# A change to a kernel

A Trainium2 kernel in raw Bass. Each change is traced through the code before it is run; then its result is given, and at the end why.

## The inputs

From the reference program:

~~~python
D_MODEL = 1024
BATCH = 1
SEQ = 512
DEPTH = 2
GRID_W = 64
CTX_LEN = 256
N_MIXERS = 2
N_A_LAYERS = (DEPTH + 1) // 2
N_B_LAYERS = DEPTH // 2
CHUNK = 64
EPS = 1e-6
N_MOD = 6
A_HEADS = 8
A_DK = D_MODEL // 16
A_DV = D_MODEL // 8
A_PROJ = 2 * A_HEADS * A_DK + 2 * A_HEADS * A_DV + 4 * A_HEADS
CONV_W = 5
B_HEADS = 8
B_DK = D_MODEL // B_HEADS
B_DV = D_MODEL // B_HEADS
B_PROJ = 2 * B_HEADS * B_DK + 2 * B_HEADS * B_DV
ROPE_BASE = 10000.0
N_EXPERTS = 16
EXPERT_FF = D_MODEL
CAPACITY_FACTOR = 2
DEPTH_2 = 1
MIX_WIDTH = D_MODEL
DA_HEADS = 4
DA_QK_DIM = 64
DA_V_DIM = 2 * DA_QK_DIM
DA_WIDTH = DA_HEADS * DA_V_DIM
GLA_HEADS = 4
GLA_V_DIM = 64
GLA_K_DIM = GLA_V_DIM // 2
GLA_WIDTH = GLA_HEADS * GLA_V_DIM
GLA_GATE_RANK = 16
GLA_GATE_NORM = 16.0
GLA_CHUNK = 64
POOL_WINDOWS = (2, 4, 8, 16)
POOL_GROUPS = 4
POOL_WIDTH = MIX_WIDTH - DA_WIDTH - GLA_WIDTH
POOL_GROUP_DIM = POOL_WIDTH // POOL_GROUPS
DA_Q_COLS = DA_HEADS * 2 * DA_QK_DIM
DA_V_COLS = DA_WIDTH
def setup_inputs(seed=0):
    out = dict(first_inputs(seed))
    for name, value in second_inputs(seed + 1).items():
        if name != "x":
            out[name + "_2"] = value
    return out
def setup_inputs(seed=0):
    import zlib
    import numpy as np
    out = dict(_drawn_inputs(seed))
    spreads = {}
    factors = {'norm_mix_g': 4.553,
     'norm_ffn_g': 4.888,
     'mlstm_conv_b': 8.0,
     'mlstm_igate_b': 8.0,
     'mlstm_head_norm_g': 5.833,
     'ret_group_norm_g': 8.0,
     'lambda_vecs_2': 5.166,
     'gla_gate_b_2': 5.596}
    for name, (base, spread) in spreads.items():
        noise = np.random.default_rng([zlib.crc32(name.encode()), seed]).standard_normal(out[name].shape)
        drawn = base * np.exp(spread * noise) if base else spread * noise
        out[name] = jnp.asarray(drawn.astype(out[name].dtype))
    for name, factor in factors.items():
        out[name] = (out[name] * factor).astype(out[name].dtype)
    return out
~~~

## The kernel

This version passes the check below. Parts that the changes do not touch are left out, as marked.

~~~python
from contextlib import ExitStack
import numpy as np
import concourse.bass as bass
from concourse import mybir
F32 = mybir.dt.float32
U32 = mybir.dt.uint32
ACT = mybir.ActivationFunctionType
ALU = mybir.AluOpType
AX_X = mybir.AxisListType.X
P = 128
D = 1024
KT = D // P
# ... lines 13 to 22 left out
EXPERTS = 16
CAP_LAT, CAP_CTX = 2 * LAT // EXPERTS, 2 * CTX // EXPERTS
GROUP = 32
# ... lines 26 to 79 left out
        self.mod = sb("mod", [P, DEPTH, 2, N_MOD * KT, 1])
        self.gain = sb("gain", [P, DEPTH, 2, 2, KT, 1])
        self.cond = sb("cond", [P, KT, 32])
        self.ident = sb("ident", [P, P])
        self.ones = sb("ones", [P, P])
    def col(self, name, n=0):
        return self.vec[:, VEC_AT[name] + n, :]
# ... lines 87 to 89 left out
def square_sums(ctx, nc, K, name, parts, ready, sq=None, pairs=False):
    if sq is None:
        sq = ctx.enter_context(nc.sbuf_tensor(f"{name}_sq", [P, 2, TOK], F32))
    def squares(act, sig, c=None):
# ... lines 94 to 104 left out
        step = Steps(pool, sig["sq_summed"])
# ... lines 106 to 117 left out
        for w, _, _ in layers:
# ... lines 119 to 123 left out
        self.sig = Signals(nc, name)
# ... lines 125 to 127 left out
    def place(self, g):
        layer = max(n for n in range(len(self.layers)) if self.first[n] <= g)
        return layer, g - self.first[layer]
# ... lines 131 to 133 left out
        _, kt, cols = self.layers[self.at]
# ... lines 135 to 143 left out
    def wait(self, eng, c):
        g = self.first[self.at] + c
        eng.wait_ge(self.landed[g % self.SLOTS], 16 * (g // self.SLOTS + 1))
# ... lines 147 to 154 left out
        self.K, self.dram, self.sig, self.parts = K, dram, sig, parts
        self.w = sb("ada_w", [P, KT, D])
        self.row = sb("ada_row", [P, D // 4])
        self.ps, self.ps_t = pb("ada_ps", [P, 512]), pb("ada_pst", [P, 512])
    def products(self, pe, n, landed):
        sig = self.sig
# ... lines 161 to 175 left out
        sig, K = self.sig, self.K
        layer, part = self.parts[n]
        dve.wait_ge(sig["ada_turned"], n + 1)
        turned = self.ps_t[:, 0:2 * P].rearrange("p (b c r) -> p c b r", b=2, c=4)
# ... lines 180 to 195 left out
    def __init__(self, nc, ctx, K, dram, sig, name, parts, room=None, rooms=None):
        sb = lambda n, s: ctx.enter_context(nc.sbuf_tensor(f"{name}_{n}", s, F32))
        self.K, self.dram, self.sig, self.parts = K, dram, sig, parts
        self.rooms = rooms or [(sb("ada_w", [P, 2, D])[:] if room is None else room).rearrange("p q (c n) -> p q c n", c=4)]
        self.row = sb("ada_row", [P, D // 4])
        self.bank = bank = ctx.enter_context(nc.psum_tensor(f"{name}_ada_ps", [P, 512], F32))
        self.ps, self.ps_t = bank[:, 0:256], bank[:, 256:512]
# ... lines 203 to 206 left out
        layer, part = self.parts[m // self.PIECES]
# ... lines 208 to 211 left out
        sig = self.sig
# ... lines 213 to 234 left out
        self.K, self.dram, self.sig, self.rooms = K, dram, Signals(nc, "late"), (sixth, last)
# ... lines 236 to 242 left out
        self.row, self.ps, self.ps_t = row, bank[:, 0:256], bank[:, 256:512]
    def tensor(self, pe):
        sig = self.sig
# ... lines 246 to 260 left out
        K = self.K
        dve.wait_ge(self.sig["turned"], 1)
        turned = self.ps_t.rearrange("p (b c r) -> p c b r", b=2, c=4)
# ... lines 264 to 268 left out
    sig = Signals(nc, "first")
# ... lines 270 to 328 left out
def seven(nc, K, dram, name, feed, rhs, sums, evacuate, make=True, by_token=False, mods=(), room=None, on_scalar=None,
          after=None, beside=None, limit=None, norm=None):
    _, kt, cols = feed.layers[feed.at]
    pair = by_token or cols == P
    half, hk = rhs.shape[2] // 2, kt // 2
    width = cols if pair else cols // 2
    groups = feed.chunks() // (2 if pair else 1)
    per = half // P if by_token else 1
    items = [(g, t) for g in range(groups) for t in range(per)]
    N = width if by_token else half
    sig = Signals(nc, name)
# ... lines 340 to 355 left out
    with ExitStack() as ctx:
        S = ctx.enter_context(nc.sbuf_tensor(f"{name}_s", [P, 2, 3, hk, width], F32))
        keep = ctx.enter_context(nc.sbuf_tensor(f"{name}_keep", [P, 4, N], F32))
        first, fifth, U, V = (keep[:, n] for n in range(4))
        ps = ctx.enter_context(nc.psum_tensor(f"{name}_ps", [P, 7, 512], F32))
        side = SideModulations(nc, ctx, K, dram, sig, name, mods, room) if mods else None
        bank = lambda c, n: ps[:, 6 if n == 3 else 3 * (c % 2) + n, 0:N]
# ... lines 363 to 539 left out
    for room, n, half in rooms:
# ... lines 541 to 561 left out
    def __init__(self, K, segments, gain, shift, given=False, late=None):
        self.K, self.segments, self.gain, self.shift, self.given, self.late = K, segments, gain, shift, given, late
        self.tiles = segments[-1][1] // P
    def begin(self, nc, ctx, sig, name, ps, columns):
        self.sig, self.ps, self.columns = sig, ps, columns
# ... lines 567 to 569 left out
    def wait(self, eng, k):
        eng.wait_ge(self.sig["normed"], k + 1)
    def tensor(self, pe):
        K, sig = self.K, self.sig
# ... lines 574 to 584 left out
        K, sig = self.K, self.sig
        if not self.given:
            act.wait_ge(sig["norm_summed"], 1)
            act.activation(self.root[:, 0:self.tiles], self.columns[:, 0:self.tiles], ACT.Sqrt, bias=K.col("eps"),
                           scale=1.0 / D).then_inc(sig["norm_root"], 1)
# ... lines 590 to 600 left out
        K, sig, n = self.K, self.sig, self.tiles
# ... lines 602 to 621 left out
        self.K, self.once = K, once
    def begin(self, nc, ctx, sig, name, ps, columns):
        self.sig, self.ps = sig, ps
# ... lines 625 to 627 left out
    def wait(self, eng, k):
        eng.wait_ge(self.sig["normed"], k + 1)
# ... lines 630 to 635 left out
        K, sig = self.K, self.sig
# ... lines 637 to 641 left out
        K, sig = self.K, self.sig
# ... lines 643 to 658 left out
def modulated_norm(K, layer, part, segments, given=False, late=None):
# ... lines 660 to 665 left out
def add_gated(K, layer, part):
    def evacuate(dve, step, n, a, b, psum, extra):
        cuts = [a] + [LAT] * (a < LAT < b) + [b]
        for a0, b0 in zip(cuts, cuts[1:]):
            gate = K.mod[:, layer, int(a0 >= LAT), (3 * part + 2) * KT + n, :]
            xv = K.x[:, n, a0:b0]
# ... lines 672 to 688 left out
GATE, UP, DOWN = 0, 1, 2
def route(nc, K, dram, layer, nt, streams, router, router_landed, sorting, sorting_landed, ids, shift_rows, first_gather,
# ... lines 691 to 693 left out
    sig = Signals(nc, name)
    with ExitStack() as ctx:
# ... lines 696 to 703 left out
        R = first_row[-1]
        G = sum(n for _, n in copies) // 2
# ... lines 706 to 709 left out
        place = sb("place", [R, 2 * 8])
# ... lines 711 to 713 left out
        table = sb("table", [P, 1])
# ... lines 715 to 719 left out
        turned = [ps[:, 0:G * EXPERTS].rearrange("p (g e) -> p g e", e=EXPERTS) for ps in (ps_l, ps_c)]
# ... lines 721 to 728 left out
        units = [(tt, half) for tt in range(nt) for half in range(2)]
        with nc.Block(no_gpsimd_drain=True) as block:
# ... lines 731 to 738 left out
            def _(pe):
# ... lines 740 to 761 left out
                def turn_h(u):
                    tt, half = units[u]
                    pe.wait_ge(sig["gained"], 4 * half + 4)
# ... lines 765 to 778 left out
                for r in range(len(streams)):
                    for k in range(KT):
                        q, half = k // 2, k % 2
# ... lines 782 to 784 left out
                for n in range(2):
# ... lines 786 to 788 left out
                    mm.then_inc(sig["turned"], 1)
            @block.scalar
            def _(act):
# ... lines 792 to 797 left out
                act.activation(root[:], columns, ACT.Sqrt, bias=K.col("eps"), scale=1.0 / D).then_inc(sig["root"], 1)
# ... lines 799 to 805 left out
                for u, (tt, half) in enumerate(units):
                    act.wait_ge(sig["h_turned"], u + 1)
                    act.activation(h_tok[:, tt, half * 512:(half + 1) * 512], ps_t[:, u % 4], ACT.Copy,
                                   scale=root[:, tt:tt + 1]).then_inc(sig["h_copied"], 1)
                    if half:
                        act.wait_ge(sig["h_copied"], u + 1)
                        act.dma_start(by_rows("h_rows")[:, tt], h_tok[:, tt]).then_inc(sig["h_stored"], 16)
            @block.gpsimd
            def _(pool):
                pool.wait_ge(sig["h_stored"], 16 * nt)
                pool.wait_ge(sig["ids"], len(streams))
                first_gather(pool)
            @block.vector
            def _(dve):
# ... lines 820 to 828 left out
                dve.tensor_copy(offset[:, 0:len(streams)], offset_ps).then_inc(sig["offset_out"], 1)
# ... lines 830 to 868 left out
                dve.tensor_tensor(lists[:, 0], spread(place), mine, ALU.mult).then_inc(sig["lists"], 1)
                dve.tensor_tensor(lists[:, 1], spread(best), mine, ALU.mult).then_inc(sig["lists"], 1)
                dve.wait_ge(sig["turned"], 1)
# ... lines 872 to 876 left out
                dve.tensor_copy(ids["place"][:, :, :, 0], turned[0])
                dve.wait_ge(sig["turned"], 2)
# ... lines 879 to 886 left out
class Experts:
    BESIDE = (((), (0, 1, 2), (3, 4, 11), (5, 6, 12)), ((0, 1, 2, 3, 4, 5, 6, 18), (10,), (11,), (12,)))
    def __init__(self, nc, K, dram, layer, room, slots):
        self.layer, self.room, self.SLOTS, self.dram = layer, room, slots, dram
        self.sig = Signals(nc, f"moe{layer}")
# ... lines 892 to 906 left out
        self.first_chunk = {what: 4 * n for n, what in enumerate(order)}
# ... lines 908 to 910 left out
    def home(self, n):
        at = self.slot(n)
        return self.homes[at] if at < self.SLOTS else self.guests[at - self.SLOTS]
    def wait(self, pe, n):
        pe.wait_ge(self.landed[self.slot(n)], 16 if n < self.AHEAD else 16 * ((n - self.AHEAD) // self.SLOTS + 2))
# ... lines 916 to 933 left out
def experts_stage(nc, K, dram, layer, segments, W):
    nt = LT if len(segments) == 1 else TT
    both = nt == TT
    ns = CAP_LAT + (CAP_CTX if both else 0)
    G = ns // GROUP
    name = f"moe{layer}"
    streams = [(0, LT, 0, CAP_LAT)] + ([(LT, TT, CAP_LAT, ns)] if both else [])
    h_rows = dram[f"h_rows{layer}"]
    QUARTER = D // 4
    LAST, LATE = EXPERTS - 1, EXPERTS - 2
    first_chunk = W.first_chunk
    used_up = lambda e, part: first_chunk[e, part] + 4
    with ExitStack() as ctx:
# ... lines 947 to 949 left out
        place = sb("place", [P, G, EXPERTS, 1])
        for n in range(len(W.homes), W.SLOTS):
            W.homes.append(sb(f"slot_{n}", [P, 2, D])[:])
        sig = W.sig
# ... lines 954 to 967 left out
        with ExitStack() as sub:
            sbs = lambda n, s: sub.enter_context(nc.sbuf_tensor(f"{name}_{n}", s, F32))
            xs = sbs("xs", [P, 2, G, QUARTER])
            silu, hid, hid_t = sbs("silu", [P, G, QUARTER]), sbs("hid", [P, G, QUARTER]), sbs("hid_t", [P, G, QUARTER])
            y = sbs("y", [P, G, QUARTER]) if both else None
            count = sbs("count", [P, LAT])
            alone_y = (tail[:, G * QUARTER:3 * G * QUARTER].rearrange("p (a g n) -> p a g n", a=2, g=G) if both else
                       sbs("alone_y", [P, 2, G, QUARTER]))
            last_y = alone_y[:, LAST % 2]
            onehot = sbs("onehot", [P, 2, G, LAT])
            sq = W.room[:, 0:4 * D].rearrange("p (n t) -> p n t", t=LAT)
            table = sbs("table", [P, 1])
            weigh = sbs("weigh", [P, KT, GROUP])
            ps = sub.enter_context(nc.psum_tensor(f"{name}_ps", [P, 8, 512], F32))
            sums_by_token = ps[:, 6, 0:GROUP * nt].rearrange("p (t n) -> p t n", n=GROUP)
            kept_sums = sbs("kept_sums", [P, len(streams) * P])
            acc_tok = K.h[:].rearrange("p k t -> p (k t)")[:, 0:nt * D].rearrange("p (t c) -> p t c", c=D)
            lat_ps = lambda part: ps[:, 2 * part]
            ctx_ps = lambda part: ps[:, 2 * part + 1, 0:QUARTER]
            def group_ps(part, g):
                return ps[:, 2 * part, g * QUARTER:(g + 1) * QUARTER] if g < 2 else ctx_ps(part)
            def product(pe, e, part, chunks=range(4), groups=range(G)):
                for c in chunks:
                    n = first_chunk[e, part] + c
                    W.wait(pe, n)
                    weights = W.home(n)
                    if len(weights.shape) == 3:
                        weights = weights.rearrange("p m (q c) -> p m q c", q=4)
                    for m in range(2):
                        k = 2 * c + m
                        for g in groups:
                            turned = hid_t[:, g] if part == DOWN else xs[:, e % 2, g]
                            for q in range(4):
                                mm = pe.matmul(group_ps(part, g)[32 * q:32 * q + 32], turned[:, k * GROUP:(k + 1) * GROUP],
                                               weights[:, m, q],
                                               start=(k == 0 and g != 1), stop=(k == KT - 1), skip_group_check=True)
# ... lines 1004 to 1016 stand in the diff
                    sp.dma_start(count[:], dram["count"]).then_inc(sig["count"], 16)
                    for n in range(W.AHEAD, len(W.source)):
                        last_user = n - W.AHEAD if n < W.AHEAD + W.SLOTS else n - W.SLOTS
                        sp.wait_ge(sig["w_used"], last_user + 1)
                        W.load(sp, n)
                @block.gpsimd
                def _(pool):
                    def add_up(e):
                        if e == 0:
                            pool.wait_ge(sig["zeroed"], 16)
                        pool.wait_ge(sig["y"], e + 1)
                        if e >= 1:
                            pool.wait_ge(sig["added"], 16 * G * e)
                        acc = dram[f"acc{layer}"]
                        for g in range(G):
                            pool.indirect_dma_start(out=acc, out_offset=bass.IndirectOffsetOnAxis(rows_id[:, g, e:e + 1], 0),
                                                    in_=y[:, g], in_offset=None, compute_op=ALU.add).then_inc(sig["added"], 16)
                    for e in range(LAST):
                        pool.wait_ge(sig["xs"], G + e)
# ... lines 1036 to 1081 stand in the diff
                        pe.wait_ge(sig["xs"], g + 1)
                        product(pe, 0, GATE, range(1), (g,))
                    product(pe, 0, GATE, range(1, 4))
                    for e in range(LAST):
                        if e >= 1:
                            pe.wait_ge(sig["hid"], e)
                        product(pe, e, UP)
                        if not both and e >= 1:
                            pe.wait_ge(sig["onehot"], G * e)
                            pe.wait_ge(sig["y"], e)
                            add_alone(e - 1, batches[0])
                        pe.wait_ge(sig["xs"], G + e + 1)
                        pe.wait_ge(sig["silu"], e + 1)
                        product(pe, e + 1, GATE)
                        if not both and e >= 1:
                            add_alone(e - 1, batches[1])
                        pe.wait_ge(sig["hid_t"], e + 1)
                        if e >= 1:
# ... lines 1100 to 1126 stand in the diff
                    mm.then_inc(sig["sums_turned"], 1)
                @block.scalar
                def _(act):
                    def gate(e):
                        act.wait_ge(sig["w_used"], used_up(e, GATE))
                        if e >= 1:
                            act.wait_ge(sig["hid"], e)
                        ins = act.activation(silu[:, 0:2].rearrange("p g c -> p (g c)"), lat_ps(GATE), ACT.Silu)
                        if both:
                            ins = act.activation(silu[:, 2], ctx_ps(GATE), ACT.Silu)
                        ins.then_inc(sig["silu"], 1)
                    gate(0)
                    for e in range(LAST):
                        gate(e + 1)
                        if not both:
# ... lines 1142 to 1161 stand in the diff
                        ins = act.activation(kept_sums[0:rows, r * P:(r + 1) * P], ps[0:rows, 7, r * P:(r + 1) * P], ACT.Copy)
                    ins.then_inc(sig["sums_kept"], 1)
                    act.wait_ge(sig["sums_turned"], 1)
                    act.activation(K.total[:, 0:nt, 0], sums_by_token[:, :, 0], ACT.Sqrt, bias=K.col("eps"),
                                   scale=1.0 / D).then_inc(sig["root"], 1)
                @block.vector
                def _(dve):
                    def fill_onehot(e):
# ... lines 1170 to 1180 stand in the diff
                        if batch[0] == 0 and at:
# ... lines 1182 to 1188 stand in the diff
                    def turn_first():
                        for g in range(G):
                            dve.wait_ge(sig[f"first_rows_{g}"], 16)
                            shift_and_wait(rows[:, g], shift_rows[:, g // 2])
                            dve.transpose(xs[:, 0, g], rows[:, g]).then_inc(sig["xs"], 1)
                    def turn_rows(e):
                        dve.wait_ge(sig["gathered"], 16 * G * e)
                        shift_and_wait(rows[:, 0:2], shift_rows[:, 0:1].to_broadcast([P, 2, QUARTER]))
                        if both:
                            shift_and_wait(rows[:, 2], shift_rows[:, 1])
                        if e >= 2:
                            dve.wait_ge(sig["w_used"], used_up(e - 2, UP))
# ... lines 1201 to 1203 left out
                    dve.memset(weigh[:], 1.0).then_inc(sig["weigh"], 1)
                    if not both:
                        dve.wait_ge(sig["weigh"], 1)
                        dve.tensor_tensor(weigh[:, :, 1], K.cols("final_g", KT), K.cols("final_g", KT),
                                          ALU.mult).then_inc(sig["weigh"], 1)
# ... lines 1209 to 1219 stand in the diff
                                                silu[:, 0:2].rearrange("p g c -> p (g c)"), lat_ps(UP), ALU.mult)
                        if both:
                            ins = dve.tensor_tensor(hid[:, 2], silu[:, 2], ctx_ps(UP), ALU.mult)
                        ins.then_inc(sig["hid"], 1)
                        dve.wait_ge(sig["hid"], e + 1)
# ... lines 1225 to 1240 stand in the diff
                            for g in range(G):
# ... lines 1242 to 1257 stand in the diff
                    dve.reciprocal(K.total[:, 0:nt, 0], K.total[:, 0:nt, 0])
        sig.release()
ORDER = ([4, 5, 0, 1, 2, 3], [5, 4, 3, 2, 1, 0])
def in_sequence(t, d, seg):
    rows = slice(32 * d, 32 * d + HEADS)
# ... lines 1263 to 1265 left out
def mlstm_gates(nc, ctx, K, dram, w, landed, gate_rows, gate_tok, v, chunks):
    R = 32 + HEADS
    sb = lambda n, s: ctx.enter_context(nc.sbuf_tensor(f"gates_{n}", s, F32))
    E = chunks["E"]
    ig, fg, ya, yb, yc, lf, zero = (E[0:R, n // 2, n % 2] for n in range(7))
    weights = chunks["W"][1][0:R]
    top_in, decay = sb("top_in", [R, TT]), sb("decay", [R, TT])
    ps = ctx.enter_context(nc.psum_tensor("gates_ps", [P, 1024], F32))
    ps_t = ctx.enter_context(nc.psum_tensor("gates_pst", [P, 2, 512], F32))
    turned = [ps_t[:, n, 0:m * TT * R].rearrange("p (u r) -> p u r", r=R) for n, m in ((0, 2), (1, 1))]
# ... lines 1276 to 1284 left out
    def turn(pe, sig):
        pe.wait_ge(sig["m_exp"], 1)
        for n, u, rows in ((0, 0, gate_rows[:, 0]), (0, 1, gate_rows[:, 2]), (1, 0, weights[:, 1])):
            for tt in range(TT):
                mm = pe.transpose(turned[n][:, u * TT + tt], rows[:, tt * P:(tt + 1) * P], K.ident[0:R, 0:R])
        mm.then_inc(sig["turned"], 1)
# ... lines 1291 to 1298 left out
    def chain(dve, step, sig):
# ... lines 1300 to 1311 left out
        F, g, G = ya, yb, yc
# ... lines 1313 to 1334 left out
    def keep_turned(dve, sig):
        dve.wait_ge(sig["turned"], 1)
        dve.tensor_copy(gate_tok[:, 0:2 * TT], turned[0])
        dve.tensor_copy(gate_tok[:, 2 * TT:3 * TT], turned[1])
    def store(pool, sig):
        pool.wait_ge(sig["m_exp"], 1)
        for d in range(2):
            rows, to = slice(32 * d, 32 * d + HEADS), slice(d * HEADS, (d + 1) * HEADS)
            pool.dma_start(dram["top_scratch"][to], gate_rows[rows, 1]).then_inc(sig["stored"], 16)
            pool.dma_start(dram["weight_scratch"][to], weights[rows, 0]).then_inc(sig["stored"], 16)
# ... lines 1345 to 1355 left out
def mlstm_values(nc, K, dram, feed, qk, v, o, gate_rows, gate_tok, gate_w, gate_w_landed, chunks, o_slots):
    _, kt, cols = feed.layers[feed.at]
    pairs = feed.chunks() * TT // 2
    BUFFERS = 3
    sig = Signals(nc, "v")
# ... lines 1361 to 1365 left out
    with ExitStack() as ctx:
# ... lines 1367 to 1369 left out
        ps = ctx.enter_context(nc.psum_tensor("v_ps", [P, 3, 512], F32))
        product = lambda u: ps[:, u % BUFFERS].rearrange("p (m n) -> p m n", m=2)
        with nc.Block() as block:
            @block.sync
            def _(sp):
# ... lines 1375 to 1383 left out
                sp.wait_ge(sig["turned"], 1)
# ... lines 1385 to 1393 left out
            def _(pe):
                gates["logits"](pe, sig)
                for u in range(pairs):
                    c, m = divmod(2 * u, TT)
                    feed.wait(pe, c)
# ... lines 1399 to 1412 left out
            def _(act):
                gates["exponential"](act, sig)
                for u in range(pairs):
                    c, m = divmod(2 * u, TT)
                    act.wait_ge(sig["pair_done"], u + 1)
                    act.activation(v[:, m:m + 2, 2 * c:2 * c + 2, 0:DV], product(u).rearrange("p m (h c) -> p m h c", h=2),
                                   ACT.Copy).then_inc(sig["psum_free"], 1)
# ... lines 1420 to 1444 left out
def convolve(K, qk, conv, dve, sig, c, before=0):
# ... lines 1446 to 1469 left out
    sig = chunks["sig"]
# ... lines 1471 to 1482 left out
    sig, E = chunks["sig"], chunks["E"]
# ... lines 1484 to 1489 left out
def scale_q(dve, chunks, qk, p):
    sig, W = chunks["sig"], chunks["W"]
# ... lines 1492 to 1495 left out
def mlstm_attention(nc, K, dram, qk, v, o, gate_room, gate_tok, feed, o_slots, chunks):
    sig, E, W, decay = (chunks[n] for n in ("sig", "E", "W", "decay"))
# ... lines 1498 to 1500 left out
    place = [[ORDER[d].index(t) for t in range(TT)] for d in range(2)]
    with ExitStack() as ctx:
        sb = lambda n, s: ctx.enter_context(nc.sbuf_tensor(f"mlstm_{n}", s, F32))
        room = feed.slots[:, 2:4].rearrange("p s n -> p (s n)")
# ... lines 1505 to 1514 left out
        half = lambda h: slice(A_DK * (h % 2), A_DK * (h % 2 + 1))
# ... lines 1516 to 1528 left out
        with nc.Block() as block:
# ... lines 1530 to 1545 left out
            def _(pe):
# ... lines 1547 to 1579 left out
                def o_piece(u):
# ... lines 1581 to 1587 left out
                    for k in range(4 * part, 4 * part + 4):
                        mm = pe.matmul(ps_g[:, 0:TOK // 2], w[:, k], K.h[:, k, a:a + TOK // 2], start=(k == 0), stop=(k == KT - 1),
                                       skip_group_check=True)
# ... lines 1591 to 1595 left out
                def outs(h, q):
# ... lines 1597 to 1609 left out
                    for b in range(2):
                        t = 2 * q + b
                        for d in range(2):
                            if q < 2 and h + 1 < HEADS and 2 * b + d < 3:
                                score(h + 1, 3 * q + 2 * b + d)
                            if place[d][t]:
                                mm = pe.matmul(out(n)[:, b, d], W[p % 2][half(h), d, tile(t)],
                                               state[half(h), p % 2, d, place[d][t] - 1], start=False, stop=True,
                                               skip_group_check=True)
# ... lines 1619 to 1653 left out
            def _(act):
# ... lines 1655 to 1681 left out
                EARLY, LATE, ALL = range(3), range(3, TT), range(TT)
# ... lines 1683 to 1815 left out
MLSTM_ROOMS = (3 * TOK, KT * (TOK + 6), TT * HEADS * (DV + 1), KT * TOK, Feed.SLOTS * KT * CHUNK_COLS)
def mlstm_layer(nc, K, dram, W):
    with ExitStack() as ctx:
# ... lines 1819 to 1832 left out
        with ExitStack() as sub:
            sbs = lambda n, s: sub.enter_context(nc.sbuf_tensor(f"mlstm_{n}", s, F32))
# ... lines 1835 to 1900 left out
        xv = x[:, 4 * u:4 * u + 4, 0:LAT]
# ... lines 1902 to 1928 left out
                dve.tensor_reduce(self.mean[:], self.by_head, AX_X, ALU.add).then_inc(sig["added"], 1)
# ... lines 1930 to 1934 left out
RETENTION_ROOMS = (HEADS * LAT, TT * D, HEADS * LAT, HEADS * TOK, Feed.SLOTS * KT * CHUNK_COLS)
# ... lines 1936 to 1962 left out
        later, sooner, once, ctx_f, near_x, _, sq, rstd, ctx_x = places
# ... lines 1964 to 2003 left out
        sig = rsig
# ... lines 2005 to 2185 left out
    N, W, NB = LAT // C, GLA_HEADS * GLA_DV, 5 * P
    units = [(h, i) for h in range(H) for i in (range(LT) if h < H - 1 else reversed(range(LT)))]
# ... lines 2188 to 2198 left out
        ps = ctx.enter_context(nc.psum_tensor("hym_ps", [P, 8, 512], F32))
# ... lines 2200 to 2698 left out
    def add(dve, step, n, a, b, psum, extra):
        xv = K.x[:, n, a:b]
        if extra is not None:
            step(dve.tensor_tensor(xv, xv, extra, ALU.add))
        return dve.tensor_tensor(xv, xv, psum, ALU.add)
# ... lines 2704 to 2710 left out
        sig = Signals(nc, "hym")
# ... lines 2712 to 2727 left out
        product = ctx.enter_context(nc.sbuf_tensor("ff_product", [P, 4, LAT // 2], F32))
# ... lines 2729 to 2755 left out
        K = Kept(nc, ctx)
# ... lines 2757 to 2777 left out
    where = np.where(p[:, None] < 64, (t // 64)[None, :], (t % 64)[None, :]).astype(f)
# ... lines 2779 to 2856 left out
    for layer in range(DEPTH):
# ... lines 2858 to 2890 left out
    for layer in range(DEPTH):
# ... lines 2892 to 2901 left out
~~~

## The check

Each version is built for the chip and then run in the instruction-level simulator with its race detector on. The run must end, and the outputs must be finite and agree with the reference within bounds. A version can fail by a data race, a semaphore race, a deadlock, NaN or inf, wrong values, a read of memory that it has not written, or a refusal by the build. The simulator fills memory that was never written with NaN and refuses most reads of bytes that still belong to an earlier tile. The race detector takes semaphore waits and drains, with what follows from them, as order. Queue order serves between TensorE's matmuls and transposes, except in the row-tile case below; on another engine it does not order a compute instruction's write after an earlier compute instruction's read, whatever the distance. It also counts as data races, when nothing orders them, two engines on one PSUM bank and 32-partition quadrant, reads included; two matmuls from different row tiles of one tiling mode into one bank and quadrant; and two Pool instructions in which different Q7 cores both read or both write the same 16 partitions, the cores being counted from each operand's start partition. A wait on an engine's compute instruction covers its earlier compute instructions. Most reads of SBUF or PSUM bytes last written under another tensor's name are refused, padding included.

## Change 1, to the kernel above

~~~diff
--- before.py
+++ after.py
@@ -1004,13 +1004,16 @@
                     if groups[-1] == G - 1:
                         mm.then_inc(sig["w_used"], 1)
             units = [(r, dt) for r in range(len(streams)) for j in range(2) for dt in range(j, KT, 2)]
-            BANKS, DOWN_BANKS = 7, (2 * DOWN, 2 * DOWN + 1)
-            bank = lambda u: (6 + u) % BANKS
-            room = lambda u: ((6, 7, 0, 1) if both else (1, 3, 5, 6))[u % 4]
-            ALONE = (LATE,) if both else tuple(range(LAST))
+            at_end = units if both else [(0, 4 * half + d) for half in range(2) for d in (1, 3, 0, 2)]
+            end_banks = [(6 + u) % 7 for u in range(len(units))] if both else (0, 1, 3, 5, 6, 4, 0, 1)
+            half_bank = (2 * DOWN, 2 * UP)
+            room = lambda u: (1, 3, 5, 6)[u % 4]
+            ALONE = () if both else tuple(range(LAST))
             ROUND = len(units) // 4
             batches = [range(b, b + 4) for b in range(0, len(units), 4)]
-            span = lambda u: (streams[units[u][0]][1] - streams[units[u][0]][0]) * P
+            tiles = lambda r: streams[r][1] - streams[r][0]
+            span = lambda u: tiles(units[u][0]) * P
+            end_span = lambda u: tiles(at_end[u][0]) * P
             with nc.Block() as block:
                 @block.sync
                 def _(sp):
@@ -1036,46 +1039,83 @@
                         gather(pool, e + 1)
                         if both and e >= 1:
                             add_up(e - 1)
+                    if both:
+                        add_up(LATE)
                 @block.tensor
                 def _(pe):
                     def add_alone(e, batch):
                         at = ROUND * ALONE.index(e) + batch[0] // 4
                         if at >= 1:
                             pe.wait_ge(sig["alone_summed"], 4 * at)
-                        if both:
-                            for u in batch:
-                                r, dt = units[u]
-                                t0, t1, _, _ = streams[r]
-                                for tt in range(t0, t1):
-                                    pe.matmul(ps[:, room(u), (tt - t0) * P:(tt - t0 + 1) * P],
-                                              acc_tok[:, tt, dt * P:(dt + 1) * P], K.ident[:], start=(tt == t0), stop=False,
-                                              skip_group_check=True)
-                        spread_result(batch, alone_y[:, e % 2], e % 2, room, not both, "alone_turned")
-                    def spread_result(batch, result, which, place, begin, done):
-                        r = units[batch[0]][0]
-                        groups = range(streams[r][2] // GROUP, streams[r][3] // GROUP)
-                        for g in groups:
+                        for g in range(G):
                             for u in batch:
                                 dt = units[u][1]
                                 quad = slice(32 * (dt // 2), 32 * (dt // 2) + 32)
-                                mm = pe.matmul(ps[:, place(u), 0:span(u)], result[quad, g, (dt % 2) * P:(dt % 2 + 1) * P],
-                                               onehot[quad, which, g, 0:span(u)], start=(begin and g == groups[0]),
-                                               stop=(g == groups[-1]), skip_group_check=True)
-                                if g == groups[-1]:
-                                    mm.then_inc(sig[done], 1)
-                    def add_last(batch):
+                                mm = pe.matmul(ps[:, room(u)], alone_y[quad, e % 2, g, (dt % 2) * P:(dt % 2 + 1) * P],
+                                               onehot[quad, e % 2, g], start=(g == 0), stop=(g == G - 1),
+                                               skip_group_check=True)
+                                if g == G - 1:
+                                    mm.then_inc(sig["alone_turned"], 1)
+                    def bank_is_free(u):
+                        users = [v for v in range(u) if end_banks[v] == end_banks[u]]
+                        if users:
+                            pe.wait_ge(sig["summed"], users[-1] + 1)
+                    def sum_and_last(batch):
+                        r = units[batch[0]][0]
+                        t0, t1, s0, s1 = streams[r]
                         for u in batch:
-                            if u >= BANKS:
-                                pe.wait_ge(sig["summed"], u - BANKS + 1)
-                        spread_result(batch, last_y, LAST % 2, bank, True, "turned")
+                            bank_is_free(u)
+                            for tt in range(t0, t1):
+                                pe.matmul(ps[:, end_banks[u], (tt - t0) * P:(tt - t0 + 1) * P],
+                                          acc_tok[:, tt, units[u][1] * P:(units[u][1] + 1) * P], K.ident[:], start=(tt == t0),
+                                          stop=False, skip_group_check=True)
+                        pe.wait_ge(sig["last_lat"] if r == 0 else sig["last_ctx"], 1)
+                        for g in range(s0 // GROUP, s1 // GROUP):
+                            for u in batch:
+                                dt = units[u][1]
+                                quad = slice(32 * (dt // 2), 32 * (dt // 2) + 32)
+                                mm = pe.matmul(ps[:, end_banks[u], 0:span(u)], last_y[quad, g, (dt % 2) * P:(dt % 2 + 1) * P],
+                                               onehot[quad, LAST % 2, g, 0:span(u)], start=False, stop=(g == s1 // GROUP - 1),
+                                               skip_group_check=True)
+                                if g == s1 // GROUP - 1:
+                                    mm.then_inc(sig["turned"], 1)
+                    def last_half(half, c):
+                        n = first_chunk[LAST, DOWN] + c
+                        W.wait(pe, n)
+                        weights = W.home(n)
+                        if len(weights.shape) == 3:
+                            weights = weights.rearrange("p m (q c) -> p m q c", q=4)
+                        for m in range(2):
+                            k = 2 * c + m
+                            for g in range(2):
+                                for q in range(2):
+                                    quad = 32 * (2 * g + q)
+                                    mm = pe.matmul(ps[quad:quad + 32, half_bank[half], 0:QUARTER],
+                                                   hid_t[:, g, k * GROUP:(k + 1) * GROUP], weights[:, m, 2 * half + q],
+                                                   start=(k == 0), stop=(k == KT - 1), skip_group_check=True)
+                        if c == 3:
+                            mm.then_inc(sig["last_half"], 1)
+                    def spread_half(half):
+                        for u in batches[half]:
+                            bank_is_free(u)
+                        of = {at_end[u][1] - 4 * half: u for u in batches[half]}
+                        for last, turn in enumerate((((0, 0), (2, 0), (1, 1), (3, 1)), ((1, 0), (3, 0), (0, 1), (2, 1)))):
+                            for d, g in turn:
+                                quad = slice(32 * (2 * g + d // 2), 32 * (2 * g + d // 2) + 32)
+                                mm = pe.matmul(ps[:, end_banks[of[d]]], last_y[quad, half, (d % 2) * P:(d % 2 + 1) * P],
+                                               onehot[quad, LAST % 2, g], start=(last == 0), stop=(last == 1),
+                                               skip_group_check=True)
+                                mm.then_inc(sig["turned" if last else "half_begun"], 1)
+                            if not last:
+                                pe.wait_ge(sig["half_begun"], 4 * half + 4)
                     def token_sums(batch):
                         for u in batch:
-                            r, dt = units[u]
-                            t0, t1, _, _ = streams[r]
+                            r, dt = at_end[u]
                             pe.wait_ge(sig["squared"], u + 1)
-                            for q in range(t1 - t0):
+                            for q in range(tiles(r)):
+                                final = max(v for v in range(len(at_end)) if at_end[v][0] == r)
                                 mm = pe.matmul(ps[32 * q:32 * q + 32, 7, r * P:(r + 1) * P], weigh[:, dt],
-                                               sq[:, u % 8, q * P:(q + 1) * P], start=(u == 0), stop=(dt == KT - 1),
+                                               sq[:, u % 8, q * P:(q + 1) * P], start=(u == 0), stop=(u == final),
                                                skip_group_check=True)
                             mm.then_inc(sig["sq_summed"], 1)
                     for g in range(G):
@@ -1100,27 +1140,37 @@
                             pe.wait_ge(sig["y"], e)
                         product(pe, e, DOWN)
                     pe.wait_ge(sig["hid"], LAST)
-                    product(pe, LAST, UP)
                     if both:
+                        product(pe, LAST, UP)
+                        pe.wait_ge(sig["hid_t"], EXPERTS)
+                        pe.wait_ge(sig["y"], LAST)
+                        product(pe, LAST, DOWN)
                         pe.wait_ge(sig["sum_landed"], 16)
-                    pe.wait_ge(sig["onehot"], G * (2 if both else LAST))
-                    pe.wait_ge(sig["y"], LAST)
-                    pe.wait_ge(sig["silu"], EXPERTS)
-                    add_alone(LATE, batches[0])
-                    pe.wait_ge(sig["hid_t"], EXPERTS)
-                    for c in range(4):
-                        product(pe, LAST, DOWN, range(c, c + 1))
-                        if c + 1 < len(batches):
-                            add_alone(LATE, batches[c + 1])
-                    pe.wait_ge(sig["onehot"], G * (2 if both else EXPERTS))
-                    pe.wait_ge(sig["alone_summed"], len(units) * len(ALONE))
-                    pe.wait_ge(sig["last_y"], len(streams))
-                    add_last(batches[0])
-                    add_last(batches[1])
-                    for b, batch in enumerate(batches):
-                        token_sums(batch)
-                        if b + 2 < len(batches):
-                            add_last(batches[b + 2])
+                        pe.wait_ge(sig["onehot"], G)
+                        sum_and_last(batches[0])
+                        sum_and_last(batches[1])
+                        for b, batch in enumerate(batches):
+                            token_sums(batch)
+                            if b + 2 < len(batches):
+                                sum_and_last(batches[b + 2])
+                    else:
+                        product(pe, LAST, UP, range(1))
+                        pe.wait_ge(sig["onehot"], G * LAST)
+                        pe.wait_ge(sig["y"], LAST)
+                        add_alone(LATE, batches[0])
+                        product(pe, LAST, UP, range(1, 4))
+                        add_alone(LATE, batches[1])
+                        pe.wait_ge(sig["hid_t"], EXPERTS)
+                        for c in range(4):
+                            last_half(0, c)
+                            last_half(1, c)
+                        pe.wait_ge(sig["onehot"], G * EXPERTS)
+                        pe.wait_ge(sig["alone_summed"], len(units) * len(ALONE))
+                        for half in range(2):
+                            pe.wait_ge(sig["last_lat"], half + 1)
+                            spread_half(half)
+                        for half in range(2):
+                            token_sums(batches[half])
                     pe.wait_ge(sig["sums_kept"], 1)
                     for r in range(len(streams)):
                         mm = pe.transpose(ps[:, 6, r * P:(r + 1) * P], kept_sums[:, r * P:(r + 1) * P], K.ident[:])
@@ -1142,20 +1192,27 @@
                             act.wait_ge(sig["w_used"], used_up(e, DOWN))
                             act.activation(alone_y[:, e % 2].rearrange("p g c -> p (g c)"), lat_ps(DOWN),
                                            ACT.Copy).then_inc(sig["y"], 1)
+                    act.activation(table[:], K.col("eps"), ACT.Sqrt)
                     if both:
-                        act.wait_ge(sig["added"], 16 * G * LATE)
+                        act.wait_ge(sig["added"], 16 * G * LAST)
                         act.dma_start(acc_tok, dram[f"acc{layer}"].rearrange("(t p a) c -> p t (a c)", p=P, a=4)
                                       ).then_inc(sig["sum_landed"], 16)
-                    act.wait_ge(sig["w_used"], used_up(LAST, DOWN))
-                    act.activation(last_y[:, 0:2].rearrange("p g c -> p (g c)"), lat_ps(DOWN), ACT.Copy).then_inc(sig["last_y"], 1)
-                    for u, (r, dt) in enumerate(units):
+                        act.wait_ge(sig["w_used"], used_up(LAST, DOWN))
+                        act.activation(last_y[:, 0:2].rearrange("p g c -> p (g c)"), lat_ps(DOWN), ACT.Copy
+                                       ).then_inc(sig["last_lat"], 1)
+                    else:
+                        for half in range(2):
+                            act.wait_ge(sig["last_half"], half + 1)
+                            act.activation(last_y[:, half], ps[:, half_bank[half], 0:QUARTER], ACT.Copy
+                                           ).then_inc(sig["last_lat"], 1)
+                    for u, (r, dt) in enumerate(at_end):
                         t0, t1, _, _ = streams[r]
                         act.wait_ge(sig["summed"], u + 1)
                         if u >= 8:
                             act.wait_ge(sig["sq_summed"], u - 7)
-                        act.activation(sq[:, u % 8, 0:span(u)], K.x[:, dt, t0 * P:t1 * P], ACT.Square).then_inc(sig["squared"], 1)
-                    act.activation(table[:], K.col("eps"), ACT.Sqrt)
-                    act.wait_ge(sig["sq_summed"], len(units))
+                        act.activation(sq[:, u % 8, 0:end_span(u)], K.x[:, dt, t0 * P:t1 * P], ACT.Square
+                                       ).then_inc(sig["squared"], 1)
+                    act.wait_ge(sig["sq_summed"], len(at_end))
                     act.wait_ge(sig["kept_clear"], 1)
                     for r, (t0, t1, _, _) in enumerate(streams):
                         rows = 32 * (t1 - t0)
@@ -1170,11 +1227,10 @@
                         for g in range(G):
                             dve.tensor_scalar(onehot[:, e % 2, g], count[:], place[:, g, e, :], gates[:, g, e, :], ALU.is_equal,
                                               ALU.mult).then_inc(sig["onehot"], 1)
-                    def add(u, where):
-                        r, dt = units[u]
+                    def add(r, dt, where):
                         t0, t1, _, _ = streams[r]
                         xv = K.x[:, dt, t0 * P:t1 * P]
-                        return dve.scalar_tensor_tensor(xv, ps[:, where, 0:span(u)], K.mod[:, layer, r, 5 * KT + dt, :], xv,
+                        return dve.scalar_tensor_tensor(xv, ps[:, where, 0:tiles(r) * P], K.mod[:, layer, r, 5 * KT + dt, :], xv,
                                                         ALU.mult, ALU.add)
                     def add_alone(e, batch):
                         at = len(units) * ALONE.index(e)
@@ -1182,7 +1238,7 @@
                             dve.wait_ge(sig["alone_summed"], at)
                         for u in batch:
                             dve.wait_ge(sig["alone_turned"], at + u + 1)
-                            add(u, room(u)).then_inc(sig["alone_summed"], 1)
+                            add(*units[u], room(u)).then_inc(sig["alone_summed"], 1)
                     step = Steps(dve, sig["shifted"])
                     def shift_and_wait(to, by):
                         step(dve.tensor_tensor(to, to, by, ALU.add))
@@ -1209,11 +1265,13 @@
                     dve.wait_ge(sig["count"], 16)
                     dve.memset(kept_sums[:], 0.0).then_inc(sig["kept_clear"], 1)
                     if both:
-                        fill_onehot(LATE)
                         fill_onehot(LAST)
                     for e in range(EXPERTS):
                         if e < LAST:
                             turn_rows(e + 1)
+                        elif not both:
+                            add_alone(LATE, batches[0])
+                            fill_onehot(LAST)
                         dve.wait_ge(sig["w_used"], used_up(e, UP))
                         dve.wait_ge(sig["silu"], e + 1)
                         ins = dve.tensor_tensor(hid[:, 0:2].rearrange("p g c -> p (g c)"),
@@ -1225,16 +1283,13 @@
                         dve.transpose(hid_t[:].rearrange("p g c -> p (g c)"),
                                       hid[:].rearrange("p g c -> p (g c)")).then_inc(sig["hid_t"], 1)
                         if not both:
-                            if e >= 1:
+                            if 1 <= e < LAST:
                                 add_alone(e - 1, batches[0])
-                            fill_onehot(e)
+                            if e < LAST:
+                                fill_onehot(e)
                             if e >= 1:
                                 add_alone(e - 1, batches[1])
-                        elif e == LATE:
-                            dve.wait_ge(sig["w_used"], used_up(e, DOWN))
-                            dve.tensor_copy(alone_y[:, 0, 0:2].rearrange("p g c -> p (g c)"), lat_ps(DOWN))
-                            dve.tensor_copy(alone_y[:, 0, 2], ctx_ps(DOWN)).then_inc(sig["y"], 1)
-                        elif e < LATE:
+                        elif e < LAST:
                             dve.wait_ge(sig["w_used"], used_up(e, DOWN))
                             if e >= 1:
                                 dve.wait_ge(sig["added"], 16 * G * e)
@@ -1242,16 +1297,13 @@
                                 ins = dve.tensor_scalar(y[:, g], group_ps(DOWN, g), gates[:, g, e, :], None, ALU.mult)
                             ins.then_inc(sig["y"], 1)
                     if both:
-                        for batch in batches:
-                            add_alone(LATE, batch)
-                    if both:
                         dve.wait_ge(sig["w_used"], used_up(LAST, DOWN))
-                        dve.tensor_copy(last_y[:, 2], ctx_ps(DOWN)).then_inc(sig["last_y"], 1)
-                    for u in range(len(units)):
+                        dve.tensor_copy(last_y[:, 2], ctx_ps(DOWN)).then_inc(sig["last_ctx"], 1)
+                    else:
+                        dve.wait_ge(sig["alone_summed"], len(units) * len(ALONE))
+                    for u, (r, dt) in enumerate(at_end):
                         dve.wait_ge(sig["turned"], u + 1)
-                        if u == 0:
-                            dve.wait_ge(sig["alone_summed"], len(units) * len(ALONE))
-                        add(u, bank(u)).then_inc(sig["summed"], 1)
+                        add(r, dt, end_banks[u]).then_inc(sig["summed"], 1)
                     dve.wait_ge(sig["root"], 1)
                     if not both:
                         dve.tensor_copy(K.total[:, 0:nt, 1], sums_by_token[:, :, 1])
~~~

### Trace

1. The diff, hunk by hunk.
   - Constants: `at_end`, `end_banks`, `half_bank`, `room`, `ALONE`, `end_span`.
   - Pool: `add_up(LATE)` added when `both`.
   - PE helpers: `add_alone` loses its `both` form. `sum_and_last`, `last_half`, `spread_half` and `bank_is_free` are new. `token_sums` follows `at_end`.
   - PE tail: split by `both`. Waits on `silu`, `last_y` and (for `both`) `alone_summed` go.
   - ACT tail: Sqrt on `table` moves earlier. `added` is awaited to `16*G*LAST`. `last_lat` replaces `last_y`. There are two half copies when not `both`.
   - DVE: `fill_onehot(LATE)` dropped for `both`. `add` takes (r, dt). At expert 15 `add_alone(LATE, batches[0])` and `fill_onehot(LAST)` come before `hid`. `y` covers expert 14. `last_ctx` is new, and the final adds use `end_banks`.

2. Sizes. LAT 512 and context 256 give LT 4 and TT 6. Capacities are 64 and 32, so G is 3 with `both` and 2 without. DOWN = 2, so `lat_ps(DOWN)` is bank 4 and `ctx_ps(DOWN)` is bank 5. GATE uses banks 0 and 1, UP banks 2 and 3. `units` has 16 entries with `both`, 8 without.

3. Not `both`, PE/DVE hand-offs at expert 15. Can they deadlock? PE runs UP chunk 0, then waits `onehot` 30 (fills 0 to 14 give 30) and `y` 15 (ACT after DOWN 14). `add_alone(14, b0)` has at = 28 and needs `alone_summed` 112, which DVE reaches at the end of its trip 14. DVE trip 15 then waits `alone_turned` 113 to 116, fills `onehot` to 32, and waits for all of UP. PE finishes UP, and `add_alone(14, b1)` needs 116, already given. PE then waits `hid_t` 16, and DVE gives it before its own b1 adds. No cycle. The fill overwrites `onehot[:, 1]`, last read for expert 13; its `alone_turned` was awaited at the end of trip 14. Closed.

4. Does DVE's `hid` write at 15 race the transpose of 14? `used_up(15, UP)` follows PE's wait for `hid_t` 15. That orders it. The write of `hid_t` follows DOWN 14 through the same `w_used` value. Closed.

5. `last_half`: outputs go to partitions 32*(2g+q) of bank 4 (half 0) or bank 2 (half 1), columns 0:256, each quadrant with its own start at k = 0. Bank 4 was read by ACT for expert 14, and `y` 15 was awaited. Bank 2 was read by DVE for `hid`, and `hid_t` 16 was awaited. These chunks no longer raise `w_used`, so does anything miss them? The printed loader waits for `n - SLOTS + 1`, and the printed not-`both` consumers stop at `used_up(LAST, UP)` or earlier. For n = 191 the wait is at most 188 if SLOTS is at least 4; the slot count is in omitted lines, so it is not decided here.

6. `spread_half`: could different row tiles meet in one bank? Half 0 has d 1, 3, 0, 2 in banks 0, 1, 3, 5. The first turn uses row tiles 0 (d0), 32 (d2), 64 (d1), 96 (d3) in distinct banks. The second uses tiles 0 (d1), 32 (d3), 64 (d0), 96 (d2). Each bank does change row tile, which the Trainium skill's PSUM page gives as a collision between TensorE writes if unsynchronised. `pe.wait_ge(sig["half_begun"], 4 * half + 4)` lies between. Half 1 uses banks 6, 4, 0, 1. Banks 0 and 1 wait `summed` 1 and 2, and bank 4 is behind `last_lat`. Signals in the second turn come in order d 1, 3, 0, 2, the order of `at_end`. Closed.

7. Values of the half layout: column block 4*half + d lies in quarter 2*half + d//2, at partition 32*(2g + d//2), columns (d%2)*128. The read `last_y[quad, half, ...]` matches. The one-hot is read at other quadrants than before for a given d. `product` puts a group's slots at 32q for every q, so `place` must be repeated over the quadrants for the old reads to work. The new read agrees.

8. `token_sums` not `both`: start at u = 0 opens each of four quadrants of bank 7, and stop comes at u = 7. `sq` has 8 places for 8 units. ACT writes it after `summed`, hence after every weight read. The early Sqrt writes `table` only. Closed.

9. `both`, Pool and `y`: DVE at e = 14 waits `added` 16*3*14 = 672, met by `add_up(13)` on Pool's trip 14. It then gives `y` 15. `add_up(14)` brings `added` to 720 = `16 * G * LAST`, which ACT awaits before loading `acc_tok`. PE waits `y` 15 before DOWN 15 rewrites banks 4 and 5. Closed, no deadlock. `onehot` reaches 3 = G.

10. `both`, bank reuse at the end. `end_banks` is (6+u)%7: u 0 to 3 take 6, 0, 1, 2; u 4 to 7 take 3, 4, 5, 6; u 8 takes 0. `sum_and_last(batches[0])` writes banks 6, 0, 1, 2. Readers of 0 and 1 (`silu`) and 2 and 3 (`hid`) precede `hid_t` 16. It then passes `last_lat` 1, so ACT's read of bank 4 is over. That clears u = 5.

11. Who clears bank 5 for u = 6? Its last contents are `ctx_ps(DOWN)` of expert 15, read by `dve.tensor_copy(last_y[:, 2], ctx_ps(DOWN)).then_inc(sig["last_ctx"], 1)`. PE waits `last_ctx` only when r is 1, which begins at batch 2 (u = 8). In batch 1, `bank_is_free(6)` looks for v < 6 with bank 5. The list 6, 0, 1, 2, 3, 4 has none, so no wait is issued. PE then issues `pe.matmul(ps[:, end_banks[u], ...], acc_tok...)` with start at tt = 0 into bank 5.

12. Is there an indirect order from that DVE copy to PE? PE waits between DOWN 15 and this matmul are `sum_landed` (from ACT, Pool and `y` 15, all before the copy), `onehot` 3 (early), and `last_lat` 1 (ACT alone). `summed` is incremented after the copy, but its first wait is for u = 7, bank 6, issued after u = 6's matmuls. u 0 to 5 have no earlier user. So nothing orders the copy before the write. The old tail had `pe.wait_ge(sig["last_y"], len(streams))`, covering both readers. The copy waits only for `w_used` of DOWN 15, so it can also run beside the matmul.

13. The overlap is real: the copy reads bank 5, all partitions, columns 0:256, and the matmuls write bank 5, columns 0:512. The PSUM page makes any two engines on one bank and quadrant a collision unless a semaphore separates them. Even with the copy early in time, no semaphore carries its completion to PE.

14. Remaining places: batches 2 and 3 use banks 0 to 6 and 0 again with `summed` waits for the last user (u = 8 waits 2, u = 15 waits 9). `last_ctx` is awaited there. The final transpose into bank 6 follows all sums through `sums_kept`. Nothing further.

15. Weighing: the not-`both` rewrite, its row-tile hand-off included, holds on the printed lines. The `both` path, which processes the context stream too, has PE overwriting bank 5 with no order after DVE's read of it. A detector that goes by waits meets this on every schedule. No deadlock comes earlier. The forecast is a data race on PSUM bank 5.

Verdict before the run: it fails with a data race (chance of passing: 5 in 100).

### Result

The version failed with a data race.

~~~text
PsumBankConflict: PSUM bank conflict (core 0): PE WRITE(moe0_ps) and the earlier DVE READ(moe0_ps) both use PSUM bank 5, partitions 0-31, and nothing orders them: the earlier instruction is DVE instruction #699 and engine PE is only synchronized with DVE instructions through #698.
Prior Instruction I-9964 : DVE TensorCopy wait:S[moe0_w_used]>=192 out=[dt.float32@room0_set+28672:[[29024, 128], [1, 256]]] in=[dt.float32@moe0_ps_set+2560:[[4096, 128], [1, 256]]]  update:S[moe0_last_ctx]++1
Current Instruction I-9434 :  PE Matmult out=[dt.float32@moe0_ps_set+2560:[[4096, 128], [1, 128]]] in=[dt.float32@ident_set:[[128, 128], [1, 128]], dt.float32@h_feat_set+640:[[6144, 128], [1, 128]]] start_tensor_calc=True stop_tensor_calc=False tile_size=(128, 128) tile_position=(0, 0) 
~~~

## Trying a fix

Steps 11 and 12 found this. DVE #699 is the `last_y[:, 2]` copy of bank 5, raising `moe0_last_ctx`; the `acc_tok` matmul is u = 6, with PE synchronised through #698. PE needs that count before batch 1, its first write to bank 5.

~~~diff
--- before.py
+++ after.py
@@ -1149,4 +1149,5 @@
                         pe.wait_ge(sig["onehot"], G)
                         sum_and_last(batches[0])
+                        pe.wait_ge(sig["last_ctx"], 1)
                         sum_and_last(batches[1])
                         for b, batch in enumerate(batches):
~~~

The wait carries DVE's completed copy to PE before u = 4 to 7, so bank 5 is free at u = 6. Bank 4 is already covered by `last_lat` in batch 0. The copy needs only `w_used` 192, given by DOWN 15, and precedes DVE's final adds, so no cycle arises. The later `last_ctx` waits still ask for 1. The remaining risk is a fault in the tails that this stop hid, some of it on omitted lines. Chance of passing: 86 in 100.

The patched version passed the check.

The passing run confirms that the added `last_ctx` wait removes the reported conflict and that no further fault follows in the simulator; the patched version was not run on a chip. The patch cures the fault. It gives up overlap of u = 4 and 5 with the copy, though they use banks 3 and 4. The cause's "its first write to bank 5" holds for the end batches only: `product(pe, LAST, DOWN)` writes bank 5 earlier. The printed lines show no other place to mend.

## Why change 1 failed

The deciding rule is in the check and on the Trainium skill's PSUM page: two engines on one bank and quadrant need a semaphore between them. Before the change, `pe.wait_ge(sig["last_y"], len(streams))` covered both copies before `add_last` wrote any bank.

On a chip an overlap raises `PSUM_COLLISION`, and an overwrite before the read would corrupt `last_y`. The copy likely finishes in time, because a whole batch runs first, but nothing guarantees it (not run).

The trace in hindsight. The forecast was right, for the real cause. Steps 10 to 12 decided it, and the message names exactly the copy and the matmul that they single out. Recounted values hold: 112 and 116 in step 3, 672 and 720 in step 9, waits of 2 and 9 in step 14. Step 3's "already given" says too much: DVE can give 116 without the end of UP, but nothing orders it before PE reaches that wait, so PE may wait there; no cycle arises either way. Step 5 left the slot count to omitted lines. The patched version runs the same `last_half`, `spread_half` and `add_up(LATE)` code and passed, so the questions of steps 3, 5, 6 and 9 are settled for the simulator.

To carry over. When a combined completion wait is split per stream and banks are reused by a rotating index, list for each bank the last reader from the phase before and find the wait that covers it before the first new write. A helper that looks only at users inside the new phase does not cover that reader.
